# A change to a kernel

A Trainium2 kernel in Tile. Each change is traced through the code before it is run; then its result is given, and at the end why.

## The inputs

From the reference program:

~~~python
D_MODEL = 2048
BATCH = 1
SEQ = 256
DEPTH = 1
HEAD_DIM = 128
N_HEADS_MOBA = 8
N_HEADS_DIL = 8
W_MOBA = N_HEADS_MOBA * HEAD_DIM
W_DIL = N_HEADS_DIL * HEAD_DIM
MOBA_BLOCK = 256
MOBA_TOPK = 3
MOBA_Q_CHUNK = 32
DIL_PATTERNS = ((128, 1), (512, 4), (2048, 16))
N_GROUPS = 4
EXPERTS_PER_GROUP = 8
N_EXPERTS = N_GROUPS * EXPERTS_PER_GROUP
EXPERT_TOPK = 2
D_EXPERT = D_MODEL // 4
MOE_BLOCK = 128
RMS_EPS = 1e-6
IN_COLS = 3 * W_MOBA + 3 * W_DIL + 2 * D_MODEL
kernel_name = "hybrid_moba_dilated_hmoe_block"
_drawn_inputs = setup_inputs
def setup_inputs(seed: int = 0) -> dict:
    key = jax.random.key(seed)
    ks = jax.random.split(key, 16)
    D = D_MODEL
    L = DEPTH
    def nrm(k, shape, scale):
        return jax.random.normal(k, shape, jnp.float32) * scale
    return {
        "x": nrm(ks[0], (BATCH, SEQ, D), 1.0),
        "norm1_g": 1.0 + nrm(ks[1], (L, D), 0.02),
        "w_in": nrm(ks[2], (L, D, IN_COLS), D ** -0.5),
        "b_gates": nrm(ks[3], (L, 2 * D), 0.01),
        "w_out_moba": nrm(ks[4], (L, W_MOBA, D), W_MOBA ** -0.5),
        "w_out_dil": nrm(ks[5], (L, W_DIL, D), W_DIL ** -0.5),
        "w_o": nrm(ks[6], (L, D, D), D ** -0.5),
        "norm2_g": 1.0 + nrm(ks[7], (L, D), 0.02),
        "w_group": nrm(ks[8], (L, D, N_GROUPS), D ** -0.5),
        "b_group": nrm(ks[9], (L, N_GROUPS), 0.01),
        "w_expert": nrm(ks[10], (L, D, N_EXPERTS), D ** -0.5),
        "b_expert": nrm(ks[11], (L, N_EXPERTS), 0.01),
        "w_gate": nrm(ks[12], (L, N_EXPERTS, D, D_EXPERT), D ** -0.5),
        "w_up": nrm(ks[13], (L, N_EXPERTS, D, D_EXPERT), D ** -0.5),
        "w_down": nrm(ks[14], (L, N_EXPERTS, D_EXPERT, D), D_EXPERT ** -0.5),
        "norm_f_g": 1.0 + nrm(ks[15], (D,), 0.02),
    }
def setup_inputs(seed=0):
    import zlib
    import numpy as np
    out = dict(_drawn_inputs(seed))
    spreads = {}
    factors = {'b_gates': 24.957,
     'b_group': 38.689,
     'b_expert': 13.622,
     'norm_f_g': 20.637,
     'norm1_g': 2.784,
     'norm2_g': 5.056}
    for name, (base, spread) in spreads.items():
        noise = np.random.default_rng([zlib.crc32(name.encode()), seed]).standard_normal(out[name].shape)
        drawn = base * np.exp(spread * noise) if base else spread * noise
        out[name] = __import__('jax').numpy.asarray(drawn.astype(out[name].dtype))
    for name, factor in factors.items():
        out[name] = (out[name] * factor).astype(out[name].dtype)
    return out
~~~

## The kernel

This version passes the check below. Parts that the changes do not touch are left out, as marked.

~~~python
import math
from contextlib import ExitStack
import concourse.bass as bass
import concourse.tile as tile
from concourse import mybir
from concourse.masks import make_identity
from concourse._compat import with_exitstack
F32 = mybir.dt.float32
F32R = mybir.dt.float32r
BF16 = mybir.dt.bfloat16
I32 = mybir.dt.int32
AF = mybir.ActivationFunctionType
OP = mybir.AluOpType
AX = mybir.AxisListType
P = 128
D = 2048
KT = D // P
S = 256
NT = S // P
NH = 8
HD = 128
NE = 32
NG = 4
EPG = NE // NG
CAP = 32
QUAD = P // CAP
NQ = NE // QUAD
FE = 512
EPS = 1e-6
BIG = 1e30
CH = 512
@with_exitstack
def decoder_block(ctx, tc, x, g1T, w_in, b_gates, w_out_m, w_out_d, w_o, g2T, g2r, wr, br,
# ... lines 34 to 37 left out
    slopes_m, slopes_d = slopes[0::2], slopes[1::2]
    scale = HD ** -0.5
    reg = ctx.enter_context(tc.tile_pool(name="reg", bufs=1))
    psum = ctx.enter_context(tc.tile_pool(name="psum", bufs=1, space=bass.MemoryType.PSUM))
    def region(tag, shape, dt=F32, name=None):
        return reg.tile(shape, dt, tag=tag, name=name or tag, bufs=1)
    def t2(shape, dt=F32, name="t2"):
        return reg.tile(shape, dt, tag="T2", name=name, bufs=5)
    def sm(shape, dt=F32, name="sm", bufs=6):
        return reg.tile(shape, dt, tag="sm", name=name, bufs=bufs)
    def acc(shape, name="acc"):
        return psum.tile(shape, F32, tag="acc", name=name, bufs=4)
    def tp(shape, name="tp"):
        return psum.tile(shape, F32, tag="tp", name=name, bufs=2)
    def at(shape, name="at"):
        return psum.tile(shape, F32, tag="at", name=name, bufs=2)
    HD2 = D // 2
    xs = region("X", [P, NT, D], name="xs")
    for t in range(NT):
        for i in range(2):
# ... lines 58 to 96 stand in the diff
                nc.tensor.matmul(a[t], lhs_hi[:, ts_], hi, start=(k == 0), stop=False)
                nc.tensor.matmul(a[t], lhs_hi[:, ts_], lo, start=False, stop=False)
# ... lines 99 to 110 stand in the diff
        sd = sm([P, 1], name="sd")
        nc.scalar.activation(out=sd, in_=ms, func=AF.Sqrt)
        rs = sm([P, 1], name="rs")
        nc.vector.reciprocal(rs, sd)
        dg = reg.tile([P, P], F32, tag="diag", name="diag", bufs=2)
# ... lines 116 to 122 stand in the diff
            for t in range(NT):
                nc.tensor.matmul(p[:, j, t * P:(t + 1) * P], xs[:, t, k * P:(k + 1) * P], diag[t],
                                 start=True, stop=True)
        for j in range(2):
            k = k0 + j
            h = hT[k // 8][:, k % 8]
            nc.scalar.activation(out=h[:, 0], in_=p[:, j], func=AF.Copy, scale=g1s[:, k:k + 1])
            nc.vector.scalar_tensor_tensor(out=h[:, 1], in0=p[:, j], scalar=g1s[:, k:k + 1],
# ... lines 131 to 158 stand in the diff
    v_m = mid[:, 0:2048].rearrange("p (t c) -> p t c", t=NT)
# ... lines 160 to 179 stand in the diff
            nc.vector.scalar_tensor_tensor(out=o, in0=a[h][:, 1], scalar=mul, in1=o, op0=OP.mult, op1=OP.add)
    def values(c, dst, c0):
        a = project(col_chunk(c), KT, h_parts, "v")
        for t in range(NT):
            nc.scalar.copy(out=dst[:, t, c0:c0 + CH], in_=a[t])
    def attend(h, qT, kT, v, slope, counted, o):
        i = slot_no[0] % 4
        slot_no[0] += 1
        s, pT = slots[i], slots[4 + i]
        ps = at([P, W3], name="ps")
        nc.tensor.matmul(ps[:, 0:P], qT[:, h, 0:P], kT[:, h, 0:P], start=True, stop=True)
        nc.tensor.matmul(ps[:, P:W3], qT[:, h, P:S], kT[:, h, :], start=True, stop=True)
        nc.vector.scalar_tensor_tensor(out=s, in0=dist, scalar=-slope, in1=ps, op0=OP.mult, op1=OP.add)
        nm = sm([P, 2], name="nm")
        ls = sm([P, 2], name="ls")
        rl = sm([P, 2], name="rl")
        parts = (slice(0, P), slice(P, W3))
        for q, sl in enumerate(parts):
            nc.vector.tensor_reduce(out=nm[:, q:q + 1], in_=s[:, sl], axis=AX.X, op=OP.max, negate=True)
        for q, sl in enumerate(parts):
            if counted:
                nc.scalar.activation(out=s[:, sl], in_=s[:, sl], func=AF.Exp, bias=nm[:, q:q + 1])
                nc.vector.scalar_tensor_tensor(out=s[:, sl], in0=s[:, sl], scalar=1.0, in1=cnt[:, sl],
                                               op0=OP.mult, op1=OP.mult, accum_out=ls[:, q:q + 1])
            else:
                nc.scalar.activation(out=s[:, sl], in_=s[:, sl], func=AF.Exp, bias=nm[:, q:q + 1],
                                     accum_out=ls[:, q:q + 1])
        nc.vector.reciprocal(rl, ls)
        for q, sl in enumerate(parts):
            nc.vector.tensor_scalar(s[:, sl], s[:, sl], rl[:, q:q + 1], None, op0=OP.mult)
        pt = at([P, 3, P], name="pt")
        for j in range(3):
            nc.tensor.transpose(pt[:, j], s[:, j * P:(j + 1) * P], ident)
        nc.scalar.copy(out=pT, in_=pt.rearrange("p a b -> p (a b)"))
        po = at([P, S], name="po")
# ... lines 215 to 270 stand in the diff
        pieces.append((view, shape))
    for e in range(NE):
        gv = w_gate[e].rearrange("(p k) f -> p k f", k=KT)
        uv = w_up[e].rearrange("(p k) f -> p k f", k=KT)
        dv = w_down[e].rearrange("(a p j) c -> p a j c", a=2, j=2)
        for half in range(2):
            ks = slice(8 * half, 8 * half + 8)
            plan(gv[:, ks], [P, 8, FE])
            plan(uv[:, ks], [P, 8, FE])
        if e < NE - 1:
            for a in range(2):
                plan(dv[:, a], [P, 2, D])
        else:
            plan(gf.to_broadcast([P, D]), [P, D])
            for c in range(4):
                plan(dv[:, :, :, c * CH:(c + 1) * CH], [P, 2, 2, CH])
    loaded = []
    def ring_fetch():
        view, shape = pieces[ring_no[0]]
        t = region(ring[ring_no[0] % len(ring)], shape, name="ew")
        ring_no[0] += 1
        if len(shape) == 4:
            for a in range(shape[1]):
                nc.sync.dma_start(t[:, a], view[:, a])
        else:
            nc.sync.dma_start(t, view)
        loaded.append(t)
    def ring_next():
        if not loaded:
            ring_fetch()
        return loaded.pop(0)
# ... lines 302 to 307 stand in the diff
        nc.scalar.dma_start(wrs[i], wr[:, 8 * i:8 * i + 8])
    g2s = region("g2s", [P, KT])
    nc.scalar.dma_start(g2s, g2T)
    g2p = region("g2p", [P, KT])
    nc.scalar.dma_start(g2p, g2r)
    brs = region("brs", [P, NG + NE])
    nc.scalar.dma_start(brs, br.to_broadcast([P, NG + NE]))
# ... lines 315 to 327 stand in the diff
            nc.scalar.activation(out=sq, in_=x1[:, t, cs], func=AF.Square, accum_out=ssq[:, t, c:c + 1])
# ... lines 329 to 336 stand in the diff
                k = 4 * c + j
                nc.tensor.matmul(lg[t], xT[:, j], wrs[k // 8][:, k % 8], start=(k == 0), stop=(k == KT - 1))
    mss = sm([P, NT], name="mss")
    nc.vector.tensor_reduce(out=mss, in_=ssq, axis=AX.X, op=OP.add)
    nc.vector.tensor_scalar(mss, mss, 1.0 / D, EPS, op0=OP.mult, op1=OP.add)
# ... lines 342 to 347 stand in the diff
        size = math.prod(shape)
        v = rt[:, rt_at[0]:rt_at[0] + size]
        rt_at[0] += size
        assert rt_at[0] <= CH
        if len(shape) == 2:
            v = v.rearrange("p (a b) -> p a b", a=shape[0])
        elif len(shape) == 3:
            v = v.rearrange("p (a b c) -> p a b c", a=shape[0], b=shape[1])
        return v
    L = rtile(NT, NG + NE)
    for t in range(NT):
        nc.vector.scalar_tensor_tensor(out=L[:, t], in0=lg[t], scalar=r2[:, t:t + 1], in1=brs,
                                       op0=OP.mult, op1=OP.add)
    desc = region("desc", [P, NE])
    nc.gpsimd.iota(desc, pattern=[[-1, NE]], base=NE, channel_multiplier=0,
                   allow_small_or_imprecise_dtypes=True)
    asc = region("asc", [P, CAP])
    nc.gpsimd.iota(asc, pattern=[[1, CAP]], base=1, channel_multiplier=0,
                   allow_small_or_imprecise_dtypes=True)
    tri = region("tri", [P, P], BF16)
    nc.gpsimd.memset(tri, 1.0)
    nc.gpsimd.affine_select(out=tri, in_=tri, compare_op=OP.is_gt, fill=0.0, base=0,
                            pattern=[[1, P]], channel_multiplier=-1)
# ... lines 371 to 388 left out
    nc.vector.tensor_tensor(out=ge_, in0=lgr, in1=gm.unsqueeze(2).to_broadcast([P, NT, NG]), op=OP.subtract)
    nc.scalar.activation(out=ge_, in_=ge_, func=AF.Exp)
    gp = rtile(NT)
    nc.vector.tensor_reduce(out=gp, in_=ge_, axis=AX.X, op=OP.add)
    nc.vector.tensor_scalar(gsel, gsel, 1.0, BIG, op0=OP.subtract, op1=OP.mult)
    le = rtile(NT, NE)
    nc.vector.tensor_tensor(out=le.rearrange("p t (g e) -> p (t g) e", g=NG),
                            in0=ler.rearrange("p t (g e) -> p t g e", g=NG),
                            in1=gsel.unsqueeze(3).to_broadcast([P, NT, NG, EPG]), op=OP.add)
    oh1, oh2 = rtile(NT, NE), rtile(NT, NE)
    m1, m2 = rtile(NT), rtile(NT)
    argmax(le, NE, oh1, m1)
    nc.vector.scalar_tensor_tensor(out=le, in0=oh1, scalar=-2.0 * BIG, in1=le, op0=OP.mult, op1=OP.add)
    argmax(le, NE, oh2, m2)
    e2 = rtile(NT)
    nc.vector.tensor_tensor(out=e2, in0=m2, in1=m1, op=OP.subtract)
    nc.scalar.activation(out=e2, in_=e2, func=AF.Exp)
    den = rtile(NT)
    nc.vector.scalar_tensor_tensor(out=den, in0=e2, scalar=1.0, in1=gp, op0=OP.add, op1=OP.mult)
    w1 = rtile(NT)
# ... lines 409 to 416 stand in the diff
    M = rw[:, 0:32].bitcast(BF16).rearrange("p (t e) -> p t e", t=NT)
    nc.vector.tensor_tensor(out=M, in0=oh1, in1=oh2, op=OP.add)
    rank = [tp([P, NE], name=f"rank{t}") for t in range(NT)]
    nc.tensor.matmul(rank[0], tri, M[:, 0], start=True, stop=True)
    nc.tensor.matmul(rank[1], ones, M[:, 0], start=True, stop=False)
    nc.tensor.matmul(rank[1], tri, M[:, 1], start=False, stop=True)
    for t in range(NT):
        nc.vector.scalar_tensor_tensor(out=r1[:, t], in0=rank[t], scalar=1.0, in1=M[:, t],
                                       op0=OP.add, op1=OP.mult)
    tmp = rw[:, 192:256].rearrange("p (t e) -> p t e", t=NT)
    for t in range(NT):
        nc.vector.tensor_tensor(out=wt[:, t], in0=oh1[:, t], in1=w1[:, t:t + 1].to_broadcast([P, NE]), op=OP.mult)
        nc.vector.tensor_tensor(out=tmp[:, t], in0=oh2[:, t], in1=w2[:, t:t + 1].to_broadcast([P, NE]), op=OP.mult)
    nc.vector.tensor_tensor(out=wt, in0=wt, in1=tmp, op=OP.add)
    wov = region("wov", [P, NE, NT])
    nc.vector.scalar_tensor_tensor(out=wov.rearrange("p e t -> p t e"), in0=r1, scalar=float(CAP), in1=wt,
                                   op0=OP.is_gt, op1=OP.mult)
    pcnt = tp([P, NE], name="pcnt")
    nc.tensor.matmul(pcnt, ones, M[:, 0], start=True, stop=False)
    nc.tensor.matmul(pcnt, ones, M[:, 1], start=False, stop=True)
    counts = region("counts", [P, NE + 1], I32)
    cmax = sm([P, 1], name="cmax")
# ... lines 439 to 444 stand in the diff
        dv = w_down[bass.ds(e, 1)].rearrange("o (i p) c -> p (o i) c", p=P)
        hid = []
        for fh in range(2):
            fs = slice(fh * S, (fh + 1) * S)
            a = [acc([P, S], name="da") for _ in range(4)]
            for k in range(KT):
                w = t2([P, 2, S], name="dw")
                nc.sync.dma_start(w[:, 0], gv[:, k, fs])
                nc.sync.dma_start(w[:, 1], uv[:, k, fs])
                p = tp([P, S])
                for t in range(NT):
                    nc.tensor.matmul(p[:, t * P:(t + 1) * P], x1p[:, t, k], dg[t], start=True, stop=True)
                hk = t2([P, S], name="hk")
                nc.scalar.activation(out=hk, in_=p, func=AF.Copy, scale=g2p[:, k:k + 1])
                for i in range(4):
                    nc.tensor.matmul(a[i], w[:, i // 2, (i % 2) * P:(i % 2 + 1) * P], hk,
                                     start=(k == 0), stop=(k == KT - 1))
            hh = reg.tile([P, 2, S], F32, tag="sg", name="dh", bufs=4)
            for j in range(2):
                sil = t2([P, S], name="dsil")
                nc.scalar.activation(out=sil, in_=a[j], func=AF.Silu)
# ... lines 466 to 469 left out
        for c in range(4):
            cs = slice(c * CH, (c + 1) * CH)
            a = [acc([P, CH], name="dy") for _ in range(NT)]
            for i in range(4):
                w = t2([P, CH], name="dd")
                nc.sync.dma_start(w, dv[:, i, cs])
                for t in range(NT):
                    nc.tensor.matmul(a[t], hid[i][:, t * P:(t + 1) * P], w, start=(i == 0), stop=(i == 3))
            for t in range(NT):
                nc.vector.scalar_tensor_tensor(out=x1[:, t, cs], in0=a[t], scalar=wcol[:, 0, t:t + 1],
                                               in1=x1[:, t, cs], op0=OP.mult, op1=OP.add)
    most = nc.values_load(counts[0:1, NE:NE + 1], min_val=0, max_val=S)
    with tc.If(most > CAP):
        dg2 = []
        for t in range(NT):
            dg = reg.tile([P, P], F32, tag="diag", name="diag2", bufs=2)
            nc.vector.tensor_scalar(dg, ident, r2[:, t:t + 1], None, op0=OP.mult)
            dg2.append(dg)
        with tc.For_i(0, NE) as ei:
# ... lines 489 to 619 stand in the diff
    import concourse.bacc as bacc
    from concourse.bass_utils import run_bass_kernel_spmd
    arr = lambda a: np.ascontiguousarray(np.asarray(a))
    wr = np.concatenate([arr(w_group)[0], arr(w_expert)[0]], axis=1)
    arrays = {
# ... lines 625 to 631 stand in the diff
        "g2T": arr(arr(norm2_g).reshape(KT, P).T),
        "g2r": arr(norm2_g).reshape(P, KT),
        "wr": arr(wr.reshape(KT, P, NG + NE).transpose(1, 0, 2)),
        "br": np.concatenate([arr(b_group), arr(b_expert)], axis=1),
        "w_gate": arr(w_gate)[0],
        "w_up": arr(w_up)[0],
        "w_down": arr(w_down)[0],
        "gf": arr(norm_f_g)[None],
# ... lines 640 to 643 left out
    o = nc.dram_tensor("out_0", (S, D), F32, kind="ExternalOutput").ap()
# ... lines 645 to 648 left out
~~~

## The check

Each version is built for the chip and then run in the instruction-level simulator with its race detector on. The run must end, and the outputs must be finite and agree with the reference within bounds. A version can fail by a data race, a semaphore race, a deadlock, NaN or inf, wrong values, a read of memory that it has not written, or a refusal by the build. The simulator fills memory that was never written with NaN and refuses most reads of bytes that still belong to an earlier tile. Tile gives a tile its slot at its first write; tiles of one tag take their slots in the order in which the code first writes them, while other ready work may be reordered; a deadlock over slots is found when the kernel is built.

## Change 1, to the kernel above

~~~diff
--- before.py
+++ after.py
@@ -58,39 +58,46 @@
             nc.sync.dma_start(xs[:, t, i * HD2:(i + 1) * HD2], x[t * P:(t + 1) * P, i * HD2:(i + 1) * HD2])
     g1s = region("g1s", [P, KT])
     nc.scalar.dma_start(g1s, g1T)
-    warm = sm([P, 1], name="warm")
-    nc.vector.memset(warm, 1.0)
-    nc.scalar.activation(out=warm, in_=warm, func=AF.Sqrt)
+    warm = region("warm", [P, 1])
+    one = region("one", [P, 1])
+    nc.vector.memset(one, 1.0)
+    nc.scalar.activation(out=warm, in_=one, func=AF.Sqrt)
     ident = region("ident", [P, P])
     make_identity(nc, ident)
     piece_no = [0]
-    pair_no = [0]
-    S1 = region("S", [P, 2, 2, 2, CH], F32R, name="S1")
-    S2 = region("S2", [P, 2, 2, CH], F32R, name="S2")
-    def load_piece(view):
-        t = region(f"W{piece_no[0] % 2}", [P, 8, CH], name="raw")
-        for k0 in range(0, 8, 2 if piece_no[0] == 0 else 8):
-            ks = slice(k0, k0 + (2 if piece_no[0] == 0 else 8))
-            nc.sync.dma_start(t[:, ks], view[:, ks])
+    split_no = [0]
+    S1 = region("S", [P, 4, 2, CH], F32R, name="S1")
+    def load_piece(view, small=False):
+        i = piece_no[0]
         piece_no[0] += 1
+        nk = 4 if small else 8
+        if small and i % 3 == 2:
+            t = region("S2", [P, 4, CH], name="raw")
+        elif small:
+            t = W0s[:, i % 3]
+        else:
+            t = region(f"W{i % 2}", [P, 8, CH], name="raw")
+        step = 2 if i == 0 else nk
+        for k0 in range(0, nk, step):
+            nc.sync.dma_start(t[:, k0:k0 + step], view[:, k0:k0 + step])
         return t
-    def split_pair(raw):
-        i = pair_no[0] % 3
-        pair_no[0] += 1
-        hi, lo = (S2[:, 0], S2[:, 1]) if i == 2 else (S1[:, i, 0], S1[:, i, 1])
+    def split(raw):
+        i = split_no[0] % 4
+        split_no[0] += 1
+        hi, lo = S1[:, i, 0], S1[:, i, 1]
         nc.scalar.activation(out=hi, in_=raw, func=AF.Copy)
         nc.vector.tensor_tensor(out=lo, in0=raw, in1=hi.bitcast(F32), op=OP.subtract)
         return hi, lo
-    def split_weights(view, nk):
-        for k0 in range(0, nk, 8):
-            raw = load_piece(view[:, k0:k0 + 8])
-            for kk in range(0, 8, 2):
-                hi, lo = split_pair(raw[:, kk:kk + 2])
-                for j in range(2):
-                    yield k0 + kk + j, hi[:, j], lo[:, j]
-    def project(view, nk, lhs, name):
+    def split_weights(view, nk, small=False):
+        step = 4 if small else 8
+        for k0 in range(0, nk, step):
+            raw = load_piece(view[:, k0:k0 + step], small)
+            for kk in range(step):
+                hi, lo = split(raw[:, kk])
+                yield k0 + kk, hi, lo
+    def project(view, nk, lhs, name, small=False):
         a = [acc([P, CH], name=f"{name}{t}") for t in range(NT)]
-        for k, hi, lo in split_weights(view, nk):
+        for k, hi, lo in split_weights(view, nk, small):
             lhs_hi, lhs_lo = lhs(k)
             for t in range(NT):
                 ts_ = slice(t * P, (t + 1) * P)
@@ -99,12 +106,17 @@
                 nc.tensor.matmul(a[t], lhs_lo[:, ts_], hi, start=False, stop=(k == nk - 1))
         return a
     junk = region("Q0", [P, D], name="junk")
+    junk1 = region("Q1", [P, D], name="junk1")
     diag = []
     for t in range(NT):
         ss = sm([P, 2], name="ss")
         for i in range(2):
             cs = slice(i * HD2, (i + 1) * HD2)
-            nc.scalar.activation(out=junk[:, cs], in_=xs[:, t, cs], func=AF.Square, accum_out=ss[:, i:i + 1])
+            if t == 0:
+                nc.scalar.activation(out=junk[:, cs], in_=xs[:, t, cs], func=AF.Square, accum_out=ss[:, i:i + 1])
+            else:
+                nc.vector.scalar_tensor_tensor(out=junk1[:, cs], in0=xs[:, t, cs], scalar=1.0, in1=xs[:, t, cs],
+                                               op0=OP.mult, op1=OP.mult, accum_out=ss[:, i:i + 1])
         ms = sm([P, 1], name="ms")
         nc.vector.tensor_tensor(out=ms, in0=ss[:, 0:1], in1=ss[:, 1:2], op=OP.add)
         nc.vector.tensor_scalar(ms, ms, 1.0 / D, EPS, op0=OP.mult, op1=OP.add)
@@ -116,7 +128,7 @@
         nc.vector.tensor_scalar(dg, ident, rs, None, op0=OP.mult)
         diag.append(dg)
     hT = [region(tag, [P, 8, 2, S], F32R, name="hT" + tag) for tag in ("HA", "HB")]
-    for k0 in range(0, KT, 2):
+    def norm_T(k0):
         p = tp([P, 2, S])
         for j in range(2):
             k = k0 + j
@@ -131,28 +143,6 @@
                                            in1=h[:, 0].bitcast(F32), op0=OP.mult, op1=OP.subtract)
     def h_parts(k):
         return hT[k // 8][:, k % 8, 0], hT[k // 8][:, k % 8, 1]
-    atmp = region("X", [P, 4096], name="atmp")
-    W3 = 3 * P
-    dist = atmp[:, 0:W3]
-    cnt = atmp[:, W3:2 * W3]
-    slots = [atmp[:, (2 + i) * W3:(3 + i) * W3] for i in range(8)]
-    di = slots[0].bitcast(I32)
-    nc.gpsimd.iota(di[:, 0:P], pattern=[[-1, P]], base=0, channel_multiplier=1)
-    nc.gpsimd.iota(di[:, P:W3], pattern=[[-1, 2 * P]], base=P, channel_multiplier=1)
-    nc.gpsimd.tensor_copy(out=slots[3], in_=di)
-    ge = slots[1]
-    nc.vector.tensor_scalar(ge, slots[3], 0.0, None, op0=OP.is_ge)
-    neg = slots[2]
-    nc.vector.tensor_scalar(neg, slots[3], 0.0, BIG, op0=OP.is_lt, op1=OP.mult)
-    nc.vector.tensor_tensor(out=dist, in0=slots[3], in1=neg, op=OP.add)
-    nc.vector.tensor_scalar(cnt, slots[3], 128.0, None, op0=OP.is_le)
-    for m in (4, 16):
-        ai, af = slots[4].bitcast(I32), slots[5]
-        nc.vector.tensor_scalar(ai, di, m - 1, None, op0=OP.bitwise_and)
-        nc.vector.tensor_copy(out=af, in_=ai)
-        nc.vector.tensor_scalar(af, af, 0.0, None, op0=OP.is_equal)
-        nc.vector.tensor_tensor(out=cnt, in0=cnt, in1=af, op=OP.add)
-    nc.vector.tensor_tensor(out=cnt, in0=cnt, in1=ge, op=OP.mult)
     qk_m = region("Q0", [P, 2, NH, S], name="qk_m")
     mid = region("Q1", [P, 4096], name="vm_qd")
     end = region("Q2", [P, 4096], name="kd_vd")
@@ -160,20 +150,29 @@
     qT_d = mid[:, 2048:4096].rearrange("p (h s) -> p h s", h=NH)
     kT_d = end[:, 0:2048].rearrange("p (h s) -> p h s", h=NH)
     v_d = end[:, 2048:4096].rearrange("p (t c) -> p t c", t=NT)
-    oT_hi = region("OA", [P, 2 * NH, S], F32R, name="oT_hi")
-    oT_lo = region("OB", [P, 2 * NH, S], F32R, name="oT_lo")
+    oT = [region(tag, [P, NH, 2, S], F32R, name="oT" + tag) for tag in ("OA", "OB")]
     w_in_v = w_in.rearrange("(k p) c -> p k c", p=P)
     slot_no = [0]
+    W3 = 3 * P
     def col_chunk(c):
         return w_in_v[:, :, c * CH:(c + 1) * CH]
-    def heads_T(c, dst, h0, mul):
-        a = [acc([P, 2, S], name=f"qk{h}") for h in range(4)]
-        for k, hi, lo in split_weights(col_chunk(c), KT):
-            h2 = hT[k // 8][:, k % 8]
-            for h in range(4):
-                hs = slice(h * HD, (h + 1) * HD)
-                nc.tensor.matmul(a[h], hi[:, hs], h2, start=(k == 0), stop=False)
-                nc.tensor.matmul(a[h][:, 0], lo[:, hs], h2[:, 0], start=False, stop=(k == KT - 1))
+    def project_T(view, nk, parts, name, ahead=None):
+        a = [acc([P, 2, S], name=f"{name}{i}") for i in range(4)]
+        if ahead:
+            ahead(0)
+        for k, hi, lo in split_weights(view, nk):
+            if ahead and k % 2 == 0 and k + 2 < nk:
+                ahead(k + 2)
+            h2 = parts(k)
+            for i in range(4):
+                bs = slice(i * P, (i + 1) * P)
+                nc.tensor.matmul(a[i], hi[:, bs], h2, start=(k == 0), stop=False)
+                nc.tensor.matmul(a[i][:, 0], lo[:, bs], h2[:, 0], start=False, stop=(k == nk - 1))
+        return a
+    def h_both(k):
+        return hT[k // 8][:, k % 8]
+    def heads_T(c, dst, h0, mul, ahead=None):
+        a = project_T(col_chunk(c), KT, h_both, "qk", ahead)
         for h in range(4):
             o = dst[:, h0 + h]
             nc.scalar.activation(out=o, in_=a[h][:, 0], func=AF.Copy, scale=mul)
@@ -215,56 +214,80 @@
         vh = slice(h * P, (h + 1) * P)
         nc.tensor.matmul(po, v[:, 0, vh], pT[:, 0:S], start=True, stop=False)
         nc.tensor.matmul(po[:, P:S], v[:, 1, vh], pT[:, S:W3], start=False, stop=True)
-        nc.scalar.activation(out=oT_hi[:, o], in_=po, func=AF.Copy)
-        nc.vector.tensor_tensor(out=oT_lo[:, o], in0=po, in1=oT_hi[:, o].bitcast(F32), op=OP.subtract)
+        nc.scalar.activation(out=o[:, 0], in_=po, func=AF.Copy)
+        nc.vector.tensor_tensor(out=o[:, 1], in0=po, in1=o[:, 0].bitcast(F32), op=OP.subtract)
     qT_m, kT_m = qk_m[:, 0], qk_m[:, 1]
+    heads_T(0, qT_m, 0, scale, norm_T)
+    atmp = region("X", [P, 4096], name="atmp")
+    dist = atmp[:, 0:W3]
+    cnt = atmp[:, W3:2 * W3]
+    slots = [atmp[:, (2 + i) * W3:(3 + i) * W3] for i in range(8)]
+    di = slots[0].bitcast(I32)
+    nc.gpsimd.iota(di[:, 0:P], pattern=[[-1, P]], base=0, channel_multiplier=1)
+    nc.gpsimd.iota(di[:, P:W3], pattern=[[-1, 2 * P]], base=P, channel_multiplier=1)
+    nc.gpsimd.tensor_copy(out=slots[3], in_=di)
+    ge = slots[1]
+    nc.vector.tensor_scalar(ge, slots[3], 0.0, None, op0=OP.is_ge)
+    neg = slots[2]
+    nc.vector.tensor_scalar(neg, slots[3], 0.0, BIG, op0=OP.is_lt, op1=OP.mult)
+    nc.vector.tensor_tensor(out=dist, in0=slots[3], in1=neg, op=OP.add)
+    nc.vector.tensor_scalar(cnt, slots[3], 128.0, None, op0=OP.is_le)
+    for m in (4, 16):
+        ai, af = slots[4].bitcast(I32), slots[5]
+        nc.vector.tensor_scalar(ai, di, m - 1, None, op0=OP.bitwise_and)
+        nc.vector.tensor_copy(out=af, in_=ai)
+        nc.vector.tensor_scalar(af, af, 0.0, None, op0=OP.is_equal)
+        nc.vector.tensor_tensor(out=cnt, in0=cnt, in1=af, op=OP.add)
+    nc.vector.tensor_tensor(out=cnt, in0=cnt, in1=ge, op=OP.mult)
     for half in range(2):
         h0 = 4 * half
-        heads_T(0 + half, qT_m, h0, scale)
+        if half:
+            heads_T(half, qT_m, h0, scale)
         heads_T(2 + half, kT_m, h0, 1.0)
         values(4 + half, v_m, half * CH)
         for h in range(h0, h0 + 4):
-            attend(h, qT_m, kT_m, v_m, slopes_m[h], False, h)
+            attend(h, qT_m, kT_m, v_m, slopes_m[h], False, oT[0][:, h])
     for half in range(2):
         h0 = 4 * half
         heads_T(6 + half, qT_d, h0, scale)
         heads_T(8 + half, kT_d, h0, 1.0)
         values(10 + half, v_d, half * CH)
         for h in range(h0, h0 + 4):
-            attend(h, qT_d, kT_d, v_d, slopes_d[h], True, NH + h)
+            attend(h, qT_d, kT_d, v_d, slopes_d[h], True, oT[1][:, h])
     gT_hi = region("Q0", [P, KT, S], F32R, name="gT_hi")
     gT_lo = region("Q1", [P, KT, S], F32R, name="gT_lo")
     wm_v = w_out_m.rearrange("(k p) c -> p k c", p=P)
     wd_v = w_out_d.rearrange("(k p) c -> p k c", p=P)
+    bgs = region("bgs", [P, 2 * KT])
+    nc.scalar.dma_start(bgs, b_gates)
     for c in range(4):
         cs = slice(c * CH, (c + 1) * CH)
         gates = []
         for g in range(2):
-            bg = t2([P, CH], name="bg")
-            b0 = g * D + c * CH
-            nc.sync.dma_start(bg, b_gates[:, b0:b0 + CH].to_broadcast([P, CH]))
-            a = project(col_chunk(12 + 4 * g + c), KT, h_parts, "g")
-            for t in range(NT):
-                sg = reg.tile([P, CH], F32, tag="sg", name="sg", bufs=4)
-                nc.vector.tensor_tensor(out=sg, in0=a[t], in1=bg, op=OP.add)
-                nc.scalar.activation(out=sg, in_=sg, func=AF.Sigmoid)
-                gates.append(sg)
+            a = project_T(col_chunk(12 + 4 * g + c), KT, h_both, "g")
+            sg = [reg.tile([P, 2, S], F32, tag="sg", name="sg", bufs=4) for _ in range(2)]
+            for i in range(4):
+                o = sg[i // 2][:, i % 2]
+                col = g * KT + 4 * c + i
+                nc.scalar.copy(out=o, in_=a[i][:, 0])
+                nc.vector.tensor_tensor(out=o, in0=a[i][:, 1], in1=o, op=OP.add)
+                nc.scalar.activation(out=o, in_=o, func=AF.Sigmoid, bias=bgs[:, col:col + 1])
+                gates.append(o)
         for g in range(2):
-            a = project((wm_v, wd_v)[g][:, :, cs], NH,
-                        lambda k, g=g: (oT_hi[:, g * NH + k], oT_lo[:, g * NH + k]), "y")
-            for t in range(NT):
-                sg = gates[2 * g + t]
-                nc.vector.tensor_tensor(out=sg, in0=a[t], in1=sg, op=OP.mult)
-        for t in range(NT):
-            sg = gates[t]
-            nc.vector.tensor_tensor(out=sg, in0=sg, in1=gates[2 + t], op=OP.add)
-            p = tp([P, 4, P])
-            for j in range(4):
-                nc.tensor.transpose(p[:, j], sg[:, j * P:(j + 1) * P], ident)
-            dst = (slice(None), slice(4 * c, 4 * c + 4), slice(t * P, (t + 1) * P))
-            nc.scalar.activation(out=gT_hi[dst], in_=p, func=AF.Copy)
-            nc.vector.tensor_tensor(out=gT_lo[dst], in0=p, in1=gT_hi[dst].bitcast(F32), op=OP.subtract)
-    ring = ["HA", "HB", "OA", "OB", "W0", "W1", "S", "Q0", "Q1"]
+            a = project_T((wm_v, wd_v)[g][:, :, cs], NH, lambda k, g=g: oT[g][:, k], "y")
+            for i in range(4):
+                y = t2([P, S], name="yT")
+                nc.scalar.copy(out=y, in_=a[i][:, 0])
+                nc.vector.tensor_tensor(out=y, in0=a[i][:, 1], in1=y, op=OP.add)
+                o = gates[4 * g + i]
+                nc.gpsimd.tensor_tensor(out=o, in0=y, in1=o, op=OP.mult)
+                if g == 1:
+                    m = gates[i]
+                    k = 4 * c + i
+                    nc.gpsimd.tensor_tensor(out=m, in0=m, in1=o, op=OP.add)
+                    nc.scalar.activation(out=gT_hi[:, k], in_=m, func=AF.Copy)
+                    nc.vector.tensor_tensor(out=gT_lo[:, k], in0=m, in1=gT_hi[:, k].bitcast(F32), op=OP.subtract)
+    ring = ["Q2", "HA", "HB", "OA", "OB", "W1", "W0", "S", "Q1"]
     ring_no = [0]
     pieces = []
     def plan(view, shape):
@@ -302,6 +325,8 @@
     x1 = region("X", [P, NT, D], name="x1")
     for t in range(NT):
         nc.sync.dma_start(x1[:, t], x[t * P:(t + 1) * P, :])
+    W0s = region("W0", [P, 2, 4, CH], name="W0s")
+    piece_no[0] = 3
     wo_v = w_o.rearrange("(k p) c -> p k c", p=P)
     wrs = [reg.tile([P, 8, NG + NE], F32, tag="sg", name="wrs", bufs=4) for _ in range(2)]
     for i in range(2):
@@ -315,13 +340,12 @@
     for i in range(2):
         nc.vector.tensor_tensor(out=wrs[i], in0=wrs[i],
                                 in1=g2s[:, 8 * i:8 * i + 8].unsqueeze(2).to_broadcast([P, 8, NG + NE]), op=OP.mult)
-    nc.scalar.activation(out=warm, in_=warm, func=AF.Sqrt)
-    x1p = region("Q2", [P, NT, KT, P], name="x1p")
+    nc.scalar.activation(out=warm, in_=gates[-1][:, 0:1], func=AF.Sqrt, scale=0.0, bias=one)
     lg = [at([P, NG + NE], name=f"lg{t}") for t in range(NT)]
     ssq = sm([P, NT, 4], name="ssq")
     for c in range(4):
         cs = slice(c * CH, (c + 1) * CH)
-        a = project(wo_v[:, :, cs], KT, lambda k: (gT_hi[:, k], gT_lo[:, k]), "o")
+        a = project(wo_v[:, :, cs], KT, lambda k: (gT_hi[:, k], gT_lo[:, k]), "o", small=True)
         for t in range(NT):
             nc.vector.tensor_tensor(out=x1[:, t, cs], in0=a[t], in1=x1[:, t, cs], op=OP.add)
             sq = t2([P, CH], name="sq")
@@ -329,8 +353,6 @@
             p = tp([P, 4, P])
             for j in range(4):
                 nc.tensor.transpose(p[:, j], x1[:, t, c * CH + j * P:c * CH + (j + 1) * P], ident)
-            nc.gpsimd.tensor_copy(out=x1p[:, t, :, 32 * c:32 * c + 32].rearrange("q k p -> q p k"),
-                                  in_=x1[:, t, cs].rearrange("q (p k) -> q p k", k=KT))
             xT = t2([P, 4, P], name="xT")
             nc.vector.tensor_copy(out=xT, in_=p)
             for j in range(4):
@@ -342,6 +364,10 @@
     nc.scalar.activation(out=mss, in_=mss, func=AF.Sqrt)
     r2 = region("r2", [P, NT])
     nc.vector.reciprocal(r2, mss)
+    x1p = region("Q0", [P, NT, KT, P], name="x1p")
+    for t in range(NT):
+        nc.scalar.copy(out=x1p[:, t].rearrange("q k p -> q p k"),
+                       in_=x1[:, t].rearrange("q (p k) -> q p k", k=KT))
     rt = t2([P, CH], name="rt")
     rt_at = [0]
     def rtile(*shape):
@@ -409,8 +435,6 @@
     nc.vector.reciprocal(w1, den)
     w2 = rtile(NT)
     nc.vector.tensor_tensor(out=w2, in0=w1, in1=e2, op=OP.mult)
-    for _ in range(len(ring)):
-        ring_fetch()
     held = region("held", [P, 2, NT, NE], name="held")
     r1, wt = held[:, 0], held[:, 1]
     rw = t2([P, CH], name="rw")
@@ -439,6 +463,146 @@
     nc.vector.tensor_reduce(out=cmax, in_=pcnt, axis=AX.X, op=OP.max)
     nc.vector.tensor_copy(out=counts[:, 0:NE], in_=pcnt)
     nc.vector.tensor_copy(out=counts[:, NE:NE + 1], in_=cmax)
+    xq = region("S2", [P, 2, 8, P], name="xq")
+    def onehots(q):
+        es = slice(q * QUAD, (q + 1) * QUAD)
+        og, ows = [], []
+        for t in range(NT):
+            o = t2([P, 3, QUAD, CAP], name="oh")
+            nc.vector.tensor_tensor(out=o[:, 0], in0=r1[:, t, es].unsqueeze(2).to_broadcast([P, QUAD, CAP]),
+                                    in1=asc.unsqueeze(1).to_broadcast([P, QUAD, CAP]), op=OP.is_equal)
+            nc.vector.tensor_scalar(o[:, 1], o[:, 0], r2[:, t:t + 1], None, op0=OP.mult)
+            nc.vector.tensor_tensor(out=o[:, 2], in0=o[:, 0],
+                                    in1=wt[:, t, es].unsqueeze(2).to_broadcast([P, QUAD, CAP]), op=OP.mult)
+            og.append(o[:, 1].rearrange("p e s -> p (e s)"))
+            ows.append(o[:, 2])
+        return og, ows
+    def slots_T(ows):
+        owT = reg.tile([P, S], F32, tag="owT", name="owT", bufs=2)
+        p = tp([P, S])
+        for t in range(NT):
+            nc.tensor.transpose(p[:, t * P:(t + 1) * P], ows[t].rearrange("p e s -> p (e s)"), ident)
+        nc.vector.tensor_copy(out=owT, in_=p)
+        return owT
+    def gather(og, k0):
+        p = tp([P, 4, P])
+        for j in range(4):
+            for t in range(NT):
+                nc.tensor.matmul(p[:, j], x1p[:, t, k0 + j], og[t], start=(t == 0), stop=(t == NT - 1))
+        for j in range(4):
+            k = k0 + j
+            nc.scalar.activation(out=xq[:, k // 8, k % 8], in_=p[:, j], func=AF.Copy, scale=g2p[:, k:k + 1])
+    def hidden(e, og=None):
+        s0 = (e % QUAD) * CAP
+        gu = at([P, S], name="gu")
+        for half in range(2):
+            if og:
+                gather(og, 8 * half)
+                gather(og, 8 * half + 4)
+            gw = ring_next()
+            uw = ring_next()
+            for j in range(8):
+                lhsT = xq[:, half, j, s0:s0 + CAP]
+                for c, rhs in enumerate((gw[:, j, 0:S], gw[:, j, S:FE], uw[:, j, 0:S], uw[:, j, S:FE])):
+                    nc.tensor.matmul(gu[c * CAP:(c + 1) * CAP], lhsT, rhs,
+                                     start=(half == 0 and j == 0), stop=(half == 1 and j == 7))
+        sil = t2([P, S], name="sil")
+        nc.scalar.activation(out=sil[64:128], in_=gu[0:64], func=AF.Silu)
+        hh = t2([P, S], name="hh")
+        nc.vector.tensor_tensor(out=hh[64:128], in0=gu[64:128], in1=sil[64:128], op=OP.mult)
+        ph = tp([P, 2, 64])
+        hv = hh[64:128].rearrange("q (p j) -> q j p", j=2)
+        for j in range(2):
+            nc.tensor.transpose(ph[:, j], hv[:, j], ident[64:128, 64:128])
+        hTe = t2([P, 2, 2, CAP], name="hTe")
+        nc.vector.tensor_copy(out=hTe, in_=ph.rearrange("p j (a s) -> p j a s", a=2))
+        return hTe
+    def expert(e, y, og):
+        s0 = (e % QUAD) * CAP
+        hTe = hidden(e, og)
+        py = acc([P, CH], name="py")
+        for a in range(2):
+            dw = ring_next()
+            for j in range(2):
+                for c in range(4):
+                    nc.tensor.matmul(py[c * CAP:(c + 1) * CAP], hTe[:, j, a], dw[:, j, c * CH:(c + 1) * CH],
+                                     start=(a == 0 and j == 0), stop=(a == 1 and j == 1))
+        for c in range(4):
+            src, dst = py[c * CAP:(c + 1) * CAP], y[c][s0:s0 + CAP]
+            if c % 2:
+                nc.vector.tensor_copy(out=dst, in_=src)
+            else:
+                nc.scalar.copy(out=dst, in_=src)
+    def combine(owT, yc, c):
+        cs = slice(c * CH, (c + 1) * CH)
+        for t in range(NT):
+            p = acc([P, CH], name="pc")
+            nc.tensor.matmul(p, owT[:, t * P:(t + 1) * P], yc, start=True, stop=True)
+            nc.vector.tensor_tensor(out=x1[:, t, cs], in0=p, in1=x1[:, t, cs], op=OP.add)
+    for q in range(NQ):
+        og, ows = onehots(q)
+        owT = slots_T(ows)
+        y = [reg.tile([P, CH], F32, tag="sg", name="y", bufs=4) for _ in range(4)]
+        if q == NQ - 1:
+            last = []
+            for t in range(NT):
+                o = t2([P, QUAD, CAP], name="ol")
+                nc.vector.tensor_copy(out=o, in_=ows[t][:, QUAD - 1:QUAD].to_broadcast([P, QUAD, CAP]))
+                last.append(o)
+            owl = slots_T(last)
+            for c in range(4):
+                nc.gpsimd.memset(y[c][P - CAP:P], 0.0)
+        for e in range(q * QUAD, (q + 1) * QUAD):
+            if e < NE - 1:
+                expert(e, y, og if e % QUAD == 0 else None)
+            if e == min(NE - 2, (q + 1) * QUAD - 1):
+                for c in range(4):
+                    combine(owT, y[c], c)
+    hTe = hidden(NE - 1)
+    gfs = ring_next()
+    sf = sm([P, NT, 4], name="sf")
+    nc.scalar.activation(out=warm, in_=hTe[:, 0, 0, 0:1], func=AF.Sqrt, scale=0.0, bias=one)
+    def last_down(c):
+        dw = ring_next()
+        py = acc([P, CH], name="py")
+        for i in range(4):
+            nc.tensor.matmul(py[i * CAP:(i + 1) * CAP], hTe[:, i % 2, i // 2], dw[:, i // 2, i % 2],
+                             start=True, stop=True)
+        yl = t2([P, CH], name="yl")
+        nc.scalar.copy(out=yl[:, 0:S], in_=py[:, 0:S])
+        nc.vector.tensor_copy(out=yl[:, S:CH], in_=py[:, S:CH])
+        return yl
+    def square_sums(c):
+        cs = slice(c * CH, (c + 1) * CH)
+        for t in range(NT):
+            sq = t2([P, CH], name="sq")
+            nc.scalar.activation(out=sq, in_=x1[:, t, cs], func=AF.Square, accum_out=sf[:, t, c:c + 1])
+    def norm_out(xg):
+        mf = sm([P, NT], name="mf")
+        nc.vector.tensor_reduce(out=mf, in_=sf, axis=AX.X, op=OP.add)
+        nc.vector.tensor_scalar(mf, mf, 1.0 / D, EPS, op0=OP.mult, op1=OP.add)
+        nc.scalar.activation(out=mf, in_=mf, func=AF.Sqrt)
+        rf = sm([P, NT], name="rf")
+        nc.vector.reciprocal(rf, mf)
+        for c in range(4):
+            cs = slice(c * CH, (c + 1) * CH)
+            nc.vector.tensor_scalar(xg[:, 0, cs], xg[:, 0, cs], rf[:, 0:1], None, op0=OP.mult)
+            nc.scalar.activation(out=xg[:, 1, cs], in_=xg[:, 1, cs], func=AF.Copy, scale=rf[:, 1:2])
+            for t in range(NT):
+                nc.sync.dma_start(out[t * P:(t + 1) * P, cs], xg[:, t, cs])
+    def scale_g(xg, c, eng):
+        cs = slice(c * CH, (c + 1) * CH)
+        for t in range(NT):
+            eng.tensor_tensor(out=xg[:, t, cs], in0=x1[:, t, cs], in1=gfs[:, cs], op=OP.mult)
+    xg = region(ring[ring_no[0] % len(ring)], [P, NT, D], name="xg")
+    yl = last_down(0)
+    for c in range(4):
+        nxt = last_down(c + 1) if c < 3 else None
+        combine(owl, yl, c)
+        square_sums(c)
+        scale_g(xg, c, nc.gpsimd)
+        yl = nxt
+    norm_out(xg)
     def dense_expert(e, dg):
         gv = w_gate[bass.ds(e, 1)].rearrange("o (p k) f -> p (o k) f", k=KT)
         uv = w_up[bass.ds(e, 1)].rearrange("o (p k) f -> p (o k) f", k=KT)
@@ -489,131 +653,10 @@
             many = nc.values_load(counts[0:1, bass.ds(ei, 1)], min_val=0, max_val=S)
             with tc.If(many > CAP):
                 dense_expert(ei, dg2)
-    xq = region("S2", [P, 2, 8, P], name="xq")
-    def onehots(q):
-        es = slice(q * QUAD, (q + 1) * QUAD)
-        og, ows = [], []
-        for t in range(NT):
-            o = t2([P, 3, QUAD, CAP], name="oh")
-            nc.vector.tensor_tensor(out=o[:, 0], in0=r1[:, t, es].unsqueeze(2).to_broadcast([P, QUAD, CAP]),
-                                    in1=asc.unsqueeze(1).to_broadcast([P, QUAD, CAP]), op=OP.is_equal)
-            nc.vector.tensor_scalar(o[:, 1], o[:, 0], r2[:, t:t + 1], None, op0=OP.mult)
-            nc.vector.tensor_tensor(out=o[:, 2], in0=o[:, 0],
-                                    in1=wt[:, t, es].unsqueeze(2).to_broadcast([P, QUAD, CAP]), op=OP.mult)
-            og.append(o[:, 1].rearrange("p e s -> p (e s)"))
-            ows.append(o[:, 2])
-        return og, ows
-    def slots_T(ows):
-        owT = reg.tile([P, S], F32, tag="owT", name="owT", bufs=2)
-        p = tp([P, S])
-        for t in range(NT):
-            nc.tensor.transpose(p[:, t * P:(t + 1) * P], ows[t].rearrange("p e s -> p (e s)"), ident)
-        nc.vector.tensor_copy(out=owT, in_=p)
-        return owT
-    def gather(og):
-        for k0 in range(0, KT, 4):
-            p = tp([P, 4, P])
-            for j in range(4):
-                for t in range(NT):
-                    nc.tensor.matmul(p[:, j], x1p[:, t, k0 + j], og[t], start=(t == 0), stop=(t == NT - 1))
-            for j in range(4):
-                k = k0 + j
-                nc.scalar.activation(out=xq[:, k // 8, k % 8], in_=p[:, j], func=AF.Copy, scale=g2p[:, k:k + 1])
-    def hidden(e):
-        s0 = (e % QUAD) * CAP
-        gu = at([P, S], name="gu")
-        for half in range(2):
-            gw = ring_next()
-            uw = ring_next()
-            for j in range(8):
-                lhsT = xq[:, half, j, s0:s0 + CAP]
-                for c, rhs in enumerate((gw[:, j, 0:S], gw[:, j, S:FE], uw[:, j, 0:S], uw[:, j, S:FE])):
-                    nc.tensor.matmul(gu[c * CAP:(c + 1) * CAP], lhsT, rhs,
-                                     start=(half == 0 and j == 0), stop=(half == 1 and j == 7))
-        sil = t2([P, S], name="sil")
-        nc.scalar.activation(out=sil[64:128], in_=gu[0:64], func=AF.Silu)
-        hh = t2([P, S], name="hh")
-        nc.vector.tensor_tensor(out=hh[64:128], in0=gu[64:128], in1=sil[64:128], op=OP.mult)
-        ph = tp([P, 2, 64])
-        hv = hh[64:128].rearrange("q (p j) -> q j p", j=2)
-        for j in range(2):
-            nc.tensor.transpose(ph[:, j], hv[:, j], ident[64:128, 64:128])
-        hTe = t2([P, 2, 2, CAP], name="hTe")
-        nc.vector.tensor_copy(out=hTe, in_=ph.rearrange("p j (a s) -> p j a s", a=2))
-        return hTe
-    def expert(e, y):
-        s0 = (e % QUAD) * CAP
-        hTe = hidden(e)
-        py = acc([P, CH], name="py")
-        for a in range(2):
-            dw = ring_next()
-            for j in range(2):
-                for c in range(4):
-                    nc.tensor.matmul(py[c * CAP:(c + 1) * CAP], hTe[:, j, a], dw[:, j, c * CH:(c + 1) * CH],
-                                     start=(a == 0 and j == 0), stop=(a == 1 and j == 1))
         for c in range(4):
-            src, dst = py[c * CAP:(c + 1) * CAP], y[c][s0:s0 + CAP]
-            if c % 2:
-                nc.vector.tensor_copy(out=dst, in_=src)
-            else:
-                nc.scalar.copy(out=dst, in_=src)
-    def combine(owT, yc, c):
-        cs = slice(c * CH, (c + 1) * CH)
-        for t in range(NT):
-            p = acc([P, CH], name="pc")
-            nc.tensor.matmul(p, owT[:, t * P:(t + 1) * P], yc, start=True, stop=True)
-            nc.vector.tensor_tensor(out=x1[:, t, cs], in0=p, in1=x1[:, t, cs], op=OP.add)
-    for q in range(NQ):
-        og, ows = onehots(q)
-        gather(og)
-        owT = slots_T(ows)
-        y = [reg.tile([P, CH], F32, tag="sg", name="y", bufs=4) for _ in range(4)]
-        if q == NQ - 1:
-            last = []
-            for t in range(NT):
-                o = t2([P, QUAD, CAP], name="ol")
-                nc.vector.tensor_copy(out=o, in_=ows[t][:, QUAD - 1:QUAD].to_broadcast([P, QUAD, CAP]))
-                last.append(o)
-            owl = slots_T(last)
-            for c in range(4):
-                nc.gpsimd.memset(y[c][P - CAP:P], 0.0)
-        for e in range(q * QUAD, (q + 1) * QUAD):
-            if e < NE - 1:
-                expert(e, y)
-            if e == min(NE - 2, (q + 1) * QUAD - 1):
-                for c in range(4):
-                    combine(owT, y[c], c)
-    hTe = hidden(NE - 1)
-    gfs = ring_next()
-    sf = sm([P, NT, 4], name="sf")
-    nc.scalar.activation(out=warm, in_=warm, func=AF.Sqrt)
-    for c in range(4):
-        cs = slice(c * CH, (c + 1) * CH)
-        dw = ring_next()
-        py = acc([P, CH], name="py")
-        for i in range(4):
-            nc.tensor.matmul(py[i * CAP:(i + 1) * CAP], hTe[:, i % 2, i // 2], dw[:, i // 2, i % 2],
-                             start=True, stop=True)
-        yl = t2([P, CH], name="yl")
-        nc.scalar.copy(out=yl[:, 0:S], in_=py[:, 0:S])
-        nc.vector.tensor_copy(out=yl[:, S:CH], in_=py[:, S:CH])
-        combine(owl, yl, c)
-        for t in range(NT):
-            sq = t2([P, CH], name="sq")
-            nc.scalar.activation(out=sq, in_=x1[:, t, cs], func=AF.Square, accum_out=sf[:, t, c:c + 1])
-            nc.gpsimd.tensor_tensor(out=x1[:, t, cs], in0=x1[:, t, cs], in1=gfs[:, cs], op=OP.mult)
-    mf = sm([P, NT], name="mf")
-    nc.vector.tensor_reduce(out=mf, in_=sf, axis=AX.X, op=OP.add)
-    nc.vector.tensor_scalar(mf, mf, 1.0 / D, EPS, op0=OP.mult, op1=OP.add)
-    nc.scalar.activation(out=mf, in_=mf, func=AF.Sqrt)
-    rf = sm([P, NT], name="rf")
-    nc.vector.reciprocal(rf, mf)
-    for c in range(4):
-        cs = slice(c * CH, (c + 1) * CH)
-        nc.vector.tensor_scalar(x1[:, 0, cs], x1[:, 0, cs], rf[:, 0:1], None, op0=OP.mult)
-        nc.scalar.activation(out=x1[:, 1, cs], in_=x1[:, 1, cs], func=AF.Copy, scale=rf[:, 1:2])
-        for t in range(NT):
-            nc.sync.dma_start(out[t * P:(t + 1) * P, cs], x1[:, t, cs])
+            square_sums(c)
+            scale_g(xg, c, nc.vector)
+        norm_out(xg)
 def kernel(x, norm1_g, w_in, b_gates, w_out_moba, w_out_dil, w_o, norm2_g, w_group, b_group,
            w_expert, b_expert, w_gate, w_up, w_down, norm_f_g):
     import numpy as np
@@ -625,7 +668,7 @@
         "x": arr(x)[0],
         "g1T": arr(arr(norm1_g).reshape(KT, P).T),
         "w_in": arr(w_in)[0],
-        "b_gates": arr(b_gates),
+        "b_gates": arr(arr(b_gates).reshape(2 * KT, P).T),
         "w_out_m": arr(w_out_moba)[0],
         "w_out_d": arr(w_out_dil)[0],
         "w_o": arr(w_o)[0],
~~~

### Trace

1. Hunks in order.
- `warm` becomes a region, with a new `one`; `S1` is [P,4,2,CH]; `load_piece` gains `small`, using `W0s` halves and tag S2.
- `split` works one k at a time; `project` passes `small` on.
- New `junk1` in Q1; the t=1 square sum moves to VectorE.
- `norm_T` becomes a function; the mask building moves down.
- `oT_hi`/`oT_lo` become `oT[g]` [P,NH,2,S]; `project_T` is shared, with `ahead`.
- Gates and y are computed transposed, with `bgs`; the ring order changes; the x1p copy moves to Q0 on ScalarE.
- The ring prefetch loop goes; the experts move ahead of the dense block; gathers go into `hidden`; the tail gets `xg`, `last_down`, `norm_out`; the `tc.If` comes last and repeats the output.
- The host reshapes `b_gates`.

2. Space, in bytes per partition. X, Q0-Q2, HA, HB, OA, OB, W0, W1, S are 11 × 16384 = 180224; S2 8192 gives 188416; T2 5×2048 gives 198656; sg 8192 gives 206848; owT 2048, diag 1024, ident 512 give 210432; g1s, g2s, g2p 192; brs 160; desc and asc 256; tri 256, and `ones` 256 if it is bf16 [P,P] (its line is left out); held 512; wov 256; counts 160; r2 32; sm 192. That is 212704. The change adds warm 32, one 32 and bgs 128: 212896, against 208 KiB = 212992. The Trainium skill's SBUF page gives 208 KiB only as an approximation. The sum fits by 96 bytes, with the left-out lines as the uncertainty.

3. Does `load_piece` read a name or bytes not yet there? `W0s` is assigned before the only `small=True` call. `piece_no[0] = 3`, so the sixteen small pieces are i = 3..18: i=3 takes `W0s[:, 0]`, i=4 `W0s[:, 1]`, i=5 S2, and i=18 `W0s[:, 0]`. Each DMA writes [P,4,CH] before `split` reads `raw[:, kk]` for kk 0..3. Rewriting a half waits on its readers, because it is the same tile. S2 raw is 8 KiB, as is the later `xq`. For i=0 the step is 2, so four DMAs cover 8 rows. Bytes and order agree.

4. Does `norm_T` fill hT in time? `ahead(0)` writes k=0,1; at k=0 `ahead(2)`; at k=12 `ahead(14)`; at k=14, 16<16 is false. All sixteen are written in code before `h2 = parts(k)`. PSUM: four acc and two tp, no new tag. `atmp` shares X with `xs` and is first written after all `norm_T` calls, so it gets the slot once those matmuls end. `W3` stands before `attend` runs, and `dist`, `cnt` and `slots` are set before the first `attend`.

5. `junk1` in Q1 precedes `mid`, with no later reader. `scalar_tensor_tensor` with mult, mult and `accum_out` is a legal SBUF form, and `attend` takes its sum the same way; xs·1·xs gives the squares. Each `ss` column is written before the add.

6. Are transposed gates indexed correctly? `a[i]` holds rows c·512+i·128+p. `col = g*16+4c+i`; the host array is `reshape(32,128).T`, so `bgs[p,col]` = b[g·2048+c·512+i·128+p]. The last, g=1, c=3, i=3, is col 31. Product: hi·h_hi + lo·h_hi in half 0 and hi·h_lo in half 1; ScalarE copies half 0, VectorE then adds half 1 and depends on that copy, so the bank is not shared at once. In one bank, `start` covers the full 512 columns, so the later half-bank add accumulates.

7. y: nk=8 loads one piece; `oT[g][:, k]` is [P,2,S], both parts written by `attend` for heads 0..7. GpSimd touches only `y`, `o`, `m`, all SBUF. `gT_hi[:, 4c+i]` is feature (4c+i)·128+p, matching `wo_v`'s "(k p)". All 16 are written over four c.

8. Could `warm` reading `gates[-1]` deadlock sg? Four sg slots are held at c=3. The two `wrs` tiles, written earlier in code, need two slots; the tiles of `gates[0..3]` are free after gT is formed, and only the last tile waits for `warm`. `warm` needs nothing from `wrs`, so no cycle. Its value is sqrt(0·x+1) with finite x, and it is never read.

9. Is x1p a sound snapshot? It writes `x1p[q,t,k,p]` = x1[q,t,p·16+k] after the last `project`, so Q0's `gT_hi` is finished. `combine` writes x1 later, and Tile orders that. `g2p` uses the same (p k) order.

10. Ring without prefetch: `ring_next` fetches when `loaded` is empty. Pieces number 31·6+9 = 195; consumption is 186 + 4 + 1 + 4 = 195. Tags were last used by kd_vd (Q2), hT, oT, raw, `W0s`, S1 and gT_lo, all earlier in code; Q0 is out of the ring, leaving x1p alone.

11. `gather` inside `hidden`: half 0 writes k 0..7, half 1 k 8..15, before their readers; for e=29 `og` is None and xq persists. T2 at q=7: two `oh`, two `ol`; `ol` goes after `slots_T(last)`, `oh` after the gathers, which precede `sil`. Five slots suffice, since `sil`, `hh` and `hTe` wait on nothing that waits on them.

12. Does `xg` clash with a ring piece? At that point ring_no = 191, 191 % 9 = 2, HB, and `last_down(0)` fetches piece 191 into HB too. `dw` is written first, `xg` only in `scale_g(xg, 0)`. Slots go by first write, so `xg` waits only for `last_down(0)`'s matmuls, on which `combine` already depends. `gfs` is 190, HA; the rest are OA, OB, W1. No cycle. T2 in the tail: hTe, two yl, two sq, which is five.

13. The final `tc.If`: the dense path adds to x1, which is no longer scaled by `gfs` because the product goes to `xg`. `sf` keeps an sm slot; mf and rf pairs come and go. Could the second output DMA race the first? The second `scale_g` overwrites `xg[:, t, cs]`, which must wait for the first DMA reading those bytes. The Trainium skill says the full completion increment means the data has landed, so the rewrite of `out` comes after it. The `wcol` lines are left out, and the change does not alter them.

14. No fault follows from the printed lines. The riskiest access is `xg` sharing HB with the last-expert piece, closed by its first write coming after `last_down(0)`. Remaining risk is the 96-byte margin and unseen lines. The expectation is a clean run with matching outputs.

Verdict before the run: it passes the check (chance of passing: 81 in 100).

### Result

The version was refused by the build.

~~~text
ValueError: Not enough space for pool "reg" with 207.90625 kb per partition, max_allocated=0 in MemoryType.SB. There was 207.8740234375 kb per partition left
  Pool allocated at kernel.py:40
  line 689, in kernel: decoder_block(tc, *args, o)
~~~

## Trying a fix

The message gives pool `reg` a demand of 207.90625 kb, 212896 bytes per partition, exactly the sum in step 2. What is left is 207.8740234375 kb, 212863 bytes, not the 212992 that the step compared with. The overrun is 33 bytes. Before the change the sum was 212704; the 32-byte slots of `warm` and `one` and the 128 bytes of `bgs` added 192. A repair must free at least 33 bytes. Merging `warm` with `one` would free only 32 and miss by one byte. `g1s` is last read in `norm_T`, inside the first `heads_T`, while `g2s` is first written after the gates and has the same [P, KT] shape. One tag for both frees 64 bytes without touching the arithmetic. `g2p` is live to the end and keeps its own slot.

~~~diff
--- before.py
+++ after.py
@@ -332,5 +332,5 @@
     for i in range(2):
         nc.scalar.dma_start(wrs[i], wr[:, 8 * i:8 * i + 8])
-    g2s = region("g2s", [P, KT])
+    g2s = region("g1s", [P, KT], name="g2s")
     nc.scalar.dma_start(g2s, g2T)
     g2p = region("g2p", [P, KT])
~~~

The demand falls to 212832 bytes, 31 below the 212863 that are left. The DMA into `g2s` now waits for the last `norm_T` read of `g1s`; those reads depend on nothing that comes after the gates, so no slot cycle arises. Both tiles are fully written by their DMA before use. The remaining risk is a fault in the reordered tail, the shared HB slot or the final `tc.If`, none of which the build had reached. Chance of passing: 83 in 100.

The patched version passed the check.

The run confirms that 64 bytes suffice: 212832 bytes fit, 31 to spare, and the simulator accepts the reordered tail; nothing was run on a chip. The patch cures the fault for the check. It gives up any overlap of the `g2s` load with the last reads of `g1s`. "none of which the build had reached" goes too far: the refused demand already counts the two `owT` slots, which only `slots_T` in the moved expert code allocates. The message does not show how much of the checking after that had been done. `warm` and `one` still take a padded slot each.

## Why change 1 failed

The rule that decides the case is that the padded per-partition sizes of all tags in a pool, each multiplied by its `bufs`, must fit in the room that the builder has left. That room comes from the message, not from a rounded size of SBUF. Before the change the pool stayed 159 bytes inside it. `warm` then lived in the shared `sm` tag, whose six slots remain, so moving it out freed nothing.

On a chip. The build refuses this version, so no program exists and nothing reaches a chip.

The trace in hindsight. Step 2 went wrong at its last comparison. Its count of tiles and padding was right, including its conditional 256 bytes for `ones`. The error was "The sum fits by 96 bytes", measured against 212992. The step itself noted that the Trainium skill's SBUF page gives 208 KiB only approximately, then let the approximate figure settle the question. The builder offered 129 bytes fewer.

A margin below the precision of the limit should have stayed open as a refusal risk. Step 14 names the margin as remaining risk yet still expects a clean run; the access it calls riskiest, and then closes, is `xg` sharing HB. That access stands unchanged in the patched version, and that version passed.

To carry over. When a change adds small `region` tiles to an almost full SBUF pool, add up the padded bytes, and treat a margin of about a hundred bytes against the skill's approximate 208 KiB as a likely refusal rather than a fit.
